# A change to a kernel

A Trainium2 kernel in raw Bass. Each change is traced through the code before it is run; then its result is given, and at the end why.

## The inputs

From the reference program:

~~~python
D_MODEL = 1024
BATCH = 1
SEQ = 1024
DEPTH = 1
N_MIXERS = 4
GROUP_W = D_MODEL // N_MIXERS
D_MIX = N_MIXERS * GROUP_W
NORM_EPS = 1e-6
POOL_WINDOWS = (2, 4, 8, 16)
POOL_CG = GROUP_W // 4
HEAD_DIM = 64
ATT_HEADS = GROUP_W // HEAD_DIM
ATT_KV_HEADS = 2
ATT_WINDOW = 128
ATT_BLOCK = 128
CONV_W = 3
RWKV_HEAD = 64
RWKV_HEADS = GROUP_W // RWKV_HEAD
LORA_W = 32
LORA_A = 32
LORA_V = 32
LORA_G = 64
RWKV_GN_EPS = 64e-5
N_A = GROUP_W
N_B = (ATT_HEADS + 2 * ATT_KV_HEADS) * HEAD_DIM
N_C = 3 * GROUP_W
N_D = 3 * GROUP_W + LORA_W + LORA_A + LORA_G
N_IN = N_A + N_B + N_C + N_D
N_GROUPS = 4
EXP_PER_GROUP = 8
N_EXPERTS = N_GROUPS * EXP_PER_GROUP
TOP_K_IN_GROUP = 2
D_EXPERT = 128
kernel_name = 'hybrid_parallel_heads_hmoe'
~~~

The reference program's inputs, by name, type and shape:

~~~text
x: float32 [1, 1024, 1024]
c: float32 [1, 1024]
w_ada: float32 [1, 1024, 6144]
b_ada: float32 [1, 6144]
norm1_g: float32 [1, 1024]
norm2_g: float32 [1, 1024]
w_in: float32 [1, 1024, 2432]
w_out: float32 [1, 1024, 1024]
pool_w: float32 [1, 4, 64, 64]
pool_scale: float32 [1, 256]
attn_sinks: float32 [1, 4]
conv_w: float32 [1, 3, 256]
rwkv_mu: float32 [1, 896]
rwkv_w0: float32 [1, 256]
rwkv_w2: float32 [1, 32, 256]
rwkv_a0: float32 [1, 256]
rwkv_a2: float32 [1, 32, 256]
rwkv_g2: float32 [1, 64, 256]
rwkv_k_k: float32 [1, 256]
rwkv_k_a: float32 [1, 256]
rwkv_r_k: float32 [1, 256]
rwkv_ln_g: float32 [1, 256]
rwkv_ln_b: float32 [1, 256]
rwkv_v0: float32 [0, 256]
rwkv_v1: float32 [0, 256, 32]
rwkv_v2: float32 [0, 32, 256]
moe_w_grp: float32 [1, 1024, 4]
moe_b_grp: float32 [1, 4]
moe_w_exp: float32 [1, 1024, 32]
moe_b_exp: float32 [1, 32]
moe_w_gate: float32 [1, 32, 1024, 128]
moe_w_up: float32 [1, 32, 1024, 128]
moe_w_down: float32 [1, 32, 128, 1024]
final_g: float32 [1024]
~~~

## The kernel

This version passes the check below. Parts that the changes do not touch are left out, as marked.

~~~python
from contextlib import ExitStack
import numpy as np
import concourse.bass as bass
from concourse import mybir
F32 = mybir.dt.float32
I32 = mybir.dt.int32
U32 = mybir.dt.uint32
ALU = mybir.AluOpType
ACT = mybir.ActivationFunctionType
AX = mybir.AxisListType
ds = bass.ds
P = 128
D = 1024
T = 1024
KD = D // P
NT = T // P
HD = 64
CH = 64
PAD = 16
TW = T + PAD
EPS = 1e-6
GN_EPS = 64e-5
E = 32
# ... lines 24 to 32 left out
B_R, B_K, B_V, B_LORA, B_POOL, B_Q, B_KEY, B_VAL, B_BG, B_CG, B_XI = 0, 2, 4, 6, 7, 9, 11, 12, 13, 15, 17
NB = 19
ORDER = [B_Q, B_Q + 1, B_KEY, B_VAL, B_POOL, B_POOL + 1, *range(B_BG, NB), *range(B_R, B_POOL)]
N_ATT, N_POOL, N_CONV = 4, 6, 12
MIXED = range(N_CONV, NB)
SLOT0 = 5
COL_POOL, COL_ATT, COL_CONV, COL_RWKV = 0, 256, 768, 1536
ZB = 7
R_ADA, R_G1, R_G2, R_MU, R_W0, R_A0, R_KK, R_KA, R_RK, R_LNG, R_LNB, R_PS, R_CW, NR = \
    0, 48, 56, 64, 71, 73, 75, 77, 79, 81, 83, 85, 87, 93
M_SH1, M_SC1, M_GT1, M_SH2, M_SC2, M_GT2 = 0, 8, 16, 24, 32, 40
# ... lines 44 to 48 left out
class Chain:
    def __init__(self, eng, sem):
        self.eng, self.sem, self.base, self.n, self.loop = eng, sem, 0, 0, None
    def at(self):
        return self.base + self.n if self.loop is None else self.loop[0] * self.loop[1] + (self.base + self.n)
    def note(self, ins):
        ins.then_inc(self.sem, 1)
        self.n += 1
    def wait(self):
        self.eng.wait_ge(self.sem, self.at())
    def step(self, ins):
        self.note(ins)
        self.wait()
# ... lines 62 to 67 left out
def build(nc, w, out):
    ctx = ExitStack()
    with ctx:
        def sb(name, shape, dt=F32):
            return ctx.enter_context(nc.sbuf_tensor(name, shape, dt))
        def sem(name):
            return ctx.enter_context(nc.semaphore(name))
        PS = [ctx.enter_context(nc.psum_tensor(f"bank{i}", [P, 512], F32)) for i in range(8)]
        xn2_d = nc.dram_tensor("xn2_d", [T, D], F32, kind="Internal")
        y_d = nc.dram_tensor("y_d", [2 * T, D], F32, kind="Internal")
        REG_P = sb("REG_P", [P, NB * TW])
        REG_W = sb("REG_W", [P, 15360])
        REG_Y = sb("REG_Y", [P, 8192])
        def area(reg, at, *shape):
            n = int(np.prod(shape))
            v = reg[:, at:at + n]
            names = "abcd"[:len(shape)]
            if len(shape) > 1:
                v = v.rearrange(f"p ({' '.join(names)}) -> p {' '.join(names)}", **dict(zip(names, shape)))
            return v, at + n
# ... lines 88 to 95 stand in the diff
        yT = REG_Y[:, :].rearrange("p (k t) -> p k t", k=KD)
        qz, o = area(REG_W, A_ATT, 4, P)
        vs, o = area(REG_W, o, 2 * P)
# ... lines 99 to 101 left out
        ptT, _ = area(REG_Y, 7 * T, 4, 2, P)
        pm1, o = area(REG_Y, 4 * T, TW)
        pm2, o = area(REG_Y, o, TW)
# ... lines 105 to 111 stand in the diff
        Lc, o = area(REG_W, o, 2, W2)
        Lm, o = area(REG_W, o, 2, W2)
# ... lines 114 to 119 left out
        KR, o = area(REG_W, o, 2, 2, W2)
# ... lines 121 to 132 left out
        vt_, o = area(REG_P, o, 2, 4 * HD)
        wk, o = area(REG_P, o, 8, 2, HD)
        uz, o = area(REG_P, o, 8, 2, HD)
        ab, o = area(REG_P, o, 8, 2, HD)
        ak, o = area(REG_P, o, 8, 2, HD)
# ... lines 138 to 144 left out
        wo_b, _ = area(REG_P, NB * TW - 2 * D, 2, D)
# ... lines 146 to 149 left out
        x1, o = area(REG_P, 0, NT, D)
# ... lines 151 to 158 left out
        for reg, at in places:
# ... lines 160 to 169 left out
        fg, o = area(REG_Y, o, D)
# ... lines 171 to 175 left out
        tii, o = area(REG_Y, o, 2, 2 * NT)
        tii = tii.bitcast(I32)
# ... lines 178 to 185 stand in the diff
        for name, shape in (("ga", (NT, GROUPS)), ("gb", (NT, GROUPS)), ("goh", (NT, GROUPS)), ("xm", (NT, E)), ("ky", (NT, E)),
# ... lines 187 to 192 left out
        for name in ("gm", "gi", "gp", "m1", "i1", "m2", "i2", "e2", "q1", "q2", "b1", "b2", "c1", "c2", "g1", "g2"):
# ... lines 194 to 200 stand in the diff
        ones = sb("ones", [P, P])
        msk = sb("msk", [P, 2, CH])
# ... lines 203 to 209 left out
        rc16 = sb("rc16", [P, 2, PAD])
        cnti = sb("cnti", [P, PAD], I32)
        mhalf = sb("mhalf", [P, 8])
        prow = sb("prow", [NR, P])
        pc = sb("pc", [P, NR])
# ... lines 215 to 221 left out
        mod = sb("mod", [P, 48])
        s1 = sb("s1", [P, KD])
        s2 = sb("s2", [P, KD])
# ... lines 225 to 230 stand in the diff
        nm = sb("nm", [P, 4])
# ... lines 232 to 237 left out
        S = sb("S", [P, 5, 2, HD])
# ... lines 239 to 249 left out
        def mskb():
# ... lines 251 to 265 stand in the diff
                 "w_ops w_tok w_tka w_abp w_ab w_akp w_ak w_bl w_x1 w_xp w_xa w_xta w_t1p w_t1 w_x2p w_x2t w_w1p w_w1 w_uzp w_uz "
                 "w_rgp w_G w_re w_pre w_hp w_S w_yp w_y w_mean w_yc w_bonp w_bon w_yT "
                 "wo_ld xr_ld op_ps op_x1 op_xn op_tp op_ta op_td op_lg op_lgd "
# ... lines 269 to 284 stand in the diff
        wo_v = v["w_out"].rearrange("l (k p) n -> (l p) k n", p=P)
# ... lines 286 to 289 left out
        def _(sp):
            def row(n, r, k):
                return sp.dma_start(prow[r:r + k, :], v[n])
            sp.dma_start(cc[:, :], v["c"].rearrange("b (p k) -> (b p) k", k=KD)).then_inc(s["ld_c"], 16)
# ... lines 294 to 312 stand in the diff
                    for n in range(2):
                        c0 = COL_ATT + (b - B_Q + 2 * n) * HD
                        sp.dma_start(win[:, u, :, n * HD:(n + 1) * HD], win_v[:, :, c0:c0 + HD]).then_inc(s_win[u], 16)
# ... lines 316 to 322 left out
                else:
# ... lines 324 to 329 stand in the diff
                h = 64 * (g % 2)
                sp.dma_start(pw[h:h + 64, g // 2, h:h + 64], v["pool_w"][0, g]).then_inc(s["ld_misc"], 16)
            sp.dma_start(lor[0:32, :], v["rwkv_w2"][0]).then_inc(s["ld_misc"], 16)
# ... lines 333 to 341 stand in the diff
            sp.dma_start(wr[:, :, GROUPS:], v["moe_w_exp"].rearrange("l (k p) n -> (l p) k n", p=P)).then_inc(s["ld_misc"], 16)
            for i in range(2):
                sp.dma_start(gtb[:, i], v["b_ada"][:, (2 + 3 * i) * D:(3 + 3 * i) * D].to_broadcast([P, D])).then_inc(s["ld_misc"], 16)
            sp.wait_ge(s["acc_ready"], 4)
            for i in range(2, NB):
                sp.wait_ge(s["proj_ps"], i - 1)
                load_win(i)
                for h in range(2 * (i - 4), 2 * (i - 4) + 2) if 4 <= i < 12 else ():
                    if h >= 2:
                        sp.wait_ge(s["acb_ready"], h - 1)
                    sp.dma_start(adb[:, h % 2], ada_v[:, :, 2048 + h * 256:2304 + h * 256]).then_inc(s_ada[h % 2], 16)
            sp.wait_ge(s["w_go"], 1)
            sp.dma_start(wo_a, wo_v[:, 0:KD - 2]).then_inc(s["wo_ld"], 16)
            sp.dma_start(wo_b, wo_v[:, KD - 2:]).then_inc(s["wo_ld"], 16)
            sp.wait_ge(s["w_yT"], TURNS)
            for j in range(NT):
                sp.dma_start(x1[:, j], xd[j * P:(j + 1) * P, :]).then_inc(s["xr_ld"], 16)
# ... lines 359 to 372 left out
            sp.dma_start(fg, v["final_g"].rearrange("(o n) -> o n", o=1).to_broadcast([P, D])).then_inc(s["xr_ld"], 16)
# ... lines 374 to 382 left out
            with sp.Fori(0, n_ov) as i:
                sp.wait_ge(s["ov_go"], i + 1)
                e = sp.value_load(eid_view(i), min_val=0, max_val=E - 1)
                load_expert(0, e, s["ov_w"])
            sp.wait_ge(s["f_go"], 1)
            for j in range(NT):
                for n in range(2):
# ... lines 390 to 398 stand in the diff
            def keep(o_, in_, pattern, base, cm, op=ALU.is_ge, fill=0.0):
                ch.step(gp.affine_select(out=o_, in_=in_, compare_op=op, fill=fill, base=base, pattern=pattern,
                                         channel_multiplier=cm))
            ch.note(gp.memset(ident[:, :], 0.0))
            ch.note(gp.memset(pw[:, :, :], 0.0))
# ... lines 404 to 414 stand in the diff
                b = 1 << l
                half = lmf[:, l, :].rearrange("p (n h b) -> p n h b", h=2, b=b)[:, :, 1, :]
# ... lines 417 to 434 left out
            for c in range(2):
                ch.step(gp.tensor_copy(rc16[:, c, :], cnti[:, :]))
                for h in range(2):
                    rows = rc16[64 * h:64 * h + 64, c, :]
                    ch.step(gp.tensor_scalar(rows, rows, float(2 << (2 * c + h)), None, ALU.min))
# ... lines 440 to 451 stand in the diff
            gp.wait_ge(s["pad_ready"], 1)
            gp.wait_ge(s["rt_c"], 1)
            ch.step(gp.memset(pm1[:, 0:PAD], 0.0))
            ch.step(gp.memset(pm2[:, 0:PAD], 0.0))
            for c in range(2):
                u = pT[:, B_POOL + c]
                src, dst, steps = u, pm1, 2 + 2 * c
                for n in range(steps):
# ... lines 460 to 467 left out
                    src, dst = dst, (pm2 if dst is pm1 else pm1)
                gp.tensor_tensor(pmd[:, c, :], pmd[:, c, :], u[:, PAD:], ALU.subtract).then_inc(s["pool_d"], 1)
            gp.wait_ge(s["prm_ready"], 1)
            gp.wait_ge(s["proj_act"], N_CONV)
# ... lines 472 to 548 left out
                    gp.sem_inc(s["ov_go"], 1)
            gp.wait_ge(s_sc[0], 16 * E // 2)
            n_ov = gp.value_load(idy[0:1, 0:1], min_val=1, max_val=OVT)
            with gp.Fori(0, n_ov) as i:
# ... lines 553 to 562 left out
                gp.sem_inc(s["ov_go"], 1)
            gp.wait_ge(s_sc[1], 16 * E // 2)
            gp.sem_inc(s["f_go"], 1)
# ... lines 566 to 568 left out
        def _(pe):
            def mm(o_, l, r, start=True, stop=True):
                return pe.matmul(o_, l, r, start=start, stop=stop, skip_group_check=True)
            def columns(out_, sums, n):
# ... lines 573 to 598 stand in the diff
                    pe.wait_ge(s["proj_dve"], done)
# ... lines 600 to 605 stand in the diff
            def scores(nb):
# ... lines 607 to 645 left out
            def sums(nb, gates):
                pe.wait_ge(s["acb_ready"], nb * 2 + 2)
                pe.wait_ge(s["att_v"], nb + 1)
                if gates:
                    last = mm(PS[6][:, :], ones[:, :], acb.rearrange("p a b -> p (a b)"))
# ... lines 651 to 658 stand in the diff
            project(0, 32 * 4, 5, lambda: (flip_probs(0, 0), sums(1, True)))
            def beside(g, u, gates):
# ... lines 661 to 688 left out
            def hb(h):
                return slice(64 * (h % 2), 64 * (h % 2) + 64)
            def cr(c):
                return slice(64 * c, 64 * c + 64)
# ... lines 693 to 721 left out
            def norm_flip(k):
                pe.wait_ge(s["w_nrp"], k)
                pe.transpose(PS[4][0:8, P:2 * P], nrp[:, :], ident[:, :]).then_inc(s["w_nrt"], 1)
# ... lines 725 to 734 left out
            def mean_sums(m):
# ... lines 736 to 738 left out
                mm(PS[5][:, :], bones[:, :], yb.rearrange("p a t -> p (a t)")).then_inc(s["w_mean"], 1)
            def flip_in(bank, src, count):
                for n in range(2):
                    for p in range(2):
                        last = pe.transpose(PS[bank][:, (2 * n + p) * P:(2 * n + p + 1) * P], src(p, slice(n * P, (n + 1) * P)),
# ... lines 744 to 758 stand in the diff
                        last = mm(PS[bank][cr(c), h * wide:(h + 1) * wide], left[cr(c), n * 4 + h, :], right(n * 4 + h, cr(c)))
                last.then_inc(s[done], 1)
            def turn(m):
# ... lines 762 to 821 left out
                for n in range(2):
# ... lines 823 to 844 stand in the diff
                    wait("w_G", 2, c + 1)
                    wait("w_re", 2, c + 1)
                    for n in range(2):
                        for h in range(4):
                            i, at = n * 4 + h, (n * 2 + h // 2) * HD
                            o_ = PS[2 + c][hb(h), at:at + HD]
                            mm(o_, bt[cr(c), n, h * HD:(h + 1) * HD], uz[cr(c), i, 0, :], n == 0 and h < 2, False)
                            last = mm(o_, kt[cr(c), n, h * HD:(h + 1) * HD], vt_[cr(c), n, h * HD:(h + 1) * HD], False, False)
                    last.then_inc(s["w_pre"], 1)
                if more:
                    norm_back(front_norm(m + 1))
                wait("w_pre", 4, 4)
                for n in range(2):
                    for c in range(2):
# ... lines 859 to 861 left out
                        for h in range(4):
                            at = (n * 2 + h // 2) * HD
                            last = mm(PS[2 + c][hb(h), at:at + HD], G[hb(h), n, c, h // 2, :], S[hb(h), i % 5, h // 2, :], False, True)
                        last.then_inc(s["w_hp"], 1)
                        for h in range(4):
                            at = (n * 2 + h // 2) * HD
# ... lines 868 to 962 left out
        def _(act):
            def fn(o_, i_, f=ACT.Copy, **kw):
                return act.activation(o_, i_, f, **kw)
# ... lines 966 to 984 stand in the diff
                    pT[:, ds(blk, 1), PAD:PAD + 512].rearrange("p o t -> p (o t)")
                if blk is None and i in MIXED:
                    b = ORDER[i]
                    fn(dst, PS[2 * par][:, :], scale=om[:, b:b + 1]).then_inc(s["proj_act"], 1)
                else:
                    fn(dst, PS[2 * par][:, :]).then_inc(s["proj_act"], 1)
            def queries(nb):
# ... lines 992 to 994 left out
                at = slice(nb * P + PAD - P * (1 - k0), nb * P + PAD + P) if isinstance(nb, int) else ds(nb * P + (PAD - P), 2 * P)
# ... lines 996 to 1001 left out
                fn(vs[:, k0 * P:], pT[:, B_VAL, at]).then_inc(s["att_q"], 1)
            def values(nb, par):
                k0 = 1 if isinstance(nb, int) and nb == 0 else 0
                act.wait_ge(s["att_vps"], nb + 1)
                fn(vt[:, par, k0:, :], PS[6][:, k0 * P:256].rearrange("p (a b) -> p a b", b=P)).then_inc(s["att_v"], 1)
            def exps(nb, par):
# ... lines 1008 to 1011 left out
                fn(es[:, :], es[:, :], ACT.Exp).then_inc(s["att_p"], 1)
            def flipped(nb):
                k0 = 1 if isinstance(nb, int) and nb == 0 else 0
                act.wait_ge(s["att_tp"], nb + 1)
# ... lines 1016 to 1024 stand in the diff
                queries(n)
                projected(SLOT0 - 1 + n, n)
# ... lines 1027 to 1049 left out
            def squash(m):
# ... lines 1051 to 1058 left out
                for p in range(2):
                    last = fn(sq[:, p], pT[:, B_K + p, PAD + m * W2:PAD + (m + 1) * W2], ACT.Square,
                              scale=pc[:, R_KK + p:R_KK + p + 1])
                last.then_inc(s["w_sq"], 1)
            def rates(m):
                for i, (dst, done) in enumerate(((lw, "w_th"), (aa, "w_tha"))):
                    act.wait_ge(s["w_lora"], 3 * m + i + 1)
                    for p in range(2):
                        last = fn(dst[:, p], PS[6 + i][:, p * W2:(p + 1) * W2], ACT.Tanh, scale=0.5,
                                  bias=hp[:, 2 * i + p:2 * i + p + 1])
# ... lines 1069 to 1080 left out
            def turn(m):
# ... lines 1082 to 1116 left out
                for i in range(4):
                    n, c = i // 2, i % 2
                    wait("w_hp", 4, i + 1)
                    for p in range(2):
                        at = (n * 2 + p) * HD
# ... lines 1122 to 1134 left out
            def modulated(dst, j, count, tr, done, bank=4):
                act.wait_ge(s[tr], count)
                for k in range(4):
                    last = fn(dst[:, k, :], PS[bank][:, k * P:(k + 1) * P], ACT.Identity, scale=s2[:, k:k + 1],
                              bias=mod[:, M_SH2 + k:M_SH2 + k + 1])
# ... lines 1140 to 1154 left out
            def hidden(e, par, pre="m_", free=True):
# ... lines 1156 to 1158 left out
                fn(th[:, par, :], PS[2 + par][:, 0:P], ACT.Tanh, scale=0.5).then_inc(s[pre + "th"], 1)
# ... lines 1160 to 1168 left out
                hidden(i + E, 0, free=False)
# ... lines 1170 to 1177 stand in the diff
            tt, ts, stt = dve.tensor_tensor, dve.tensor_scalar, dve.scalar_tensor_tensor
# ... lines 1179 to 1182 left out
            ch.step(ts(ct[:, :], ct[:, :], 0.5, 0.5, ALU.mult, ALU.add))
            ch.step(tt(cc[:, :], cc[:, :], ct[:, :], ALU.mult))
# ... lines 1185 to 1209 stand in the diff
            ch.note(ts(hp[:, 0:4], pc[:, R_W0:R_W0 + 4], 0.5, None, ALU.mult))
            ch.note(ts(hp[:, 4:6], pc[:, R_KA:R_KA + 2], 0.5, None, ALU.mult))
            ch.note(ts(hp[:, 6:8], pc[:, R_KA:R_KA + 2], -0.5, 1.0, ALU.mult, ALU.add))
# ... lines 1213 to 1230 stand in the diff
                    pT[:, ds(blk, 1), PAD + 512:PAD + 1024].rearrange("p o t -> p (o t)")
                if blk is not None or i not in MIXED:
                    dve.tensor_copy(dst, PS[2 * par + 1][:, :]).then_inc(s["proj_dve"], 1)
# ... lines 1234 to 1237 left out
                dve.wait_ge(s["proj_act"], i + 1)
                lo, hi = pT[:, b, PAD + 1:PAD + 513], pT[:, b, PAD + 513:PAD + T]
                stt(lo, PS[2 * par][:, :], mu, lo, ALU.mult, ALU.add)
                stt(hi, PS[2 * par + 1][:, 0:511], mu, hi, ALU.mult, ALU.add).then_inc(s["proj_dve"], 1)
# ... lines 1242 to 1245 left out
            def softmax(nb, par):
# ... lines 1247 to 1256 left out
                ts(nm[:, :], mx[:, :], -1.0, None, ALU.mult).then_inc(s["att_nm"], 1)
# ... lines 1258 to 1263 left out
            def flipped(nb):
                k0 = 1 if isinstance(nb, int) and nb == 0 else 0
# ... lines 1266 to 1278 stand in the diff
                if not isinstance(n, int) or n >= 1:
                    dve.wait_ge(s["mod2_ps"], n)
                for par in range(2):
                    dve.wait_ge(s_ada[par], loads)
                    summed(acb[:, par], adb[:, par], "acb_ready")
            def gate_columns(n):
                dve.wait_ge(s["mod2_ps"], n + 1)
                dst = gtb[:, n // 6, (n % 2) * 512:(n % 2 + 1) * 512]
                tt(dst, dst, PS[6][:, :], ALU.add).then_inc(s["mod2_ready"], 1)
            def mod_columns(n):
                dve.wait_ge(s["mod2_ps"], n + 1)
                tt(mod[:, ds(n * 4 + 16, 4)], PS[6][:, 0:4], pc[:, ds(n * 4 + 16, 4)], ALU.add).then_inc(s["mod2_ready"], 1)
# ... lines 1291 to 1509 left out
            ch.step(dve.tensor_reduce(q["gp"], rt["gb"], AX.X, ALU.add))
# ... lines 1511 to 1534 left out
            def step(f):
                for n, side in enumerate(sides):
                    ch.note(f(n, *side))
                ch.wait()
# ... lines 1539 to 1577 left out
            def hidden(e, par, pre="m_", free=True):
# ... lines 1579 to 1582 left out
                stt(ac[:, par, :], a1[:, par, :], 0.5, PS[2 + par][:, P:2 * P], ALU.mult, ALU.mult).then_inc(s[pre + "act"], 1)
            def result(e, par, pre="m_", free=None):
                dve.wait_ge(s[pre + "dn"], e + 1)
                if free is not None:
                    dve.wait_ge(s_sc[par], free)
# ... lines 1588 to 1592 left out
            for e in range(E):
                if e + 1 < E:
                    modulated(xt[:, (e + 1) % 2], e + 2, "m_tx", "m_xd", 1)
                hidden(e, e % 2, free=e >= 2)
# ... lines 1597 to 1608 stand in the diff
                dve.wait_ge(s_w[j], 48 * (E // RING) + 32)
# ... lines 1610 to 1622 stand in the diff
def kernel(**inputs):
# ... lines 1624 to 1637 left out
~~~

## The check

Each version is built for the chip and then run in the instruction-level simulator with its race detector on. The run must end, and the outputs must be finite and agree with the reference within bounds. A version can fail by a data race, a semaphore race, a deadlock, NaN or inf, wrong values, a read of memory that it has not written, or a refusal by the build. The simulator fills memory that was never written with NaN and refuses most reads of bytes that still belong to an earlier tile. The race detector takes semaphore waits and drains, with what follows from them, as order. Queue order serves between TensorE's matmuls and transposes, except in the row-tile case below; on another engine it does not order a compute instruction's write after an earlier compute instruction's read, whatever the distance. It also counts as data races, when nothing orders them, two engines on one PSUM bank and 32-partition quadrant, reads included; two matmuls from different row tiles of one tiling mode into one bank and quadrant; and two Pool instructions in which different Q7 cores both read or both write the same 16 partitions, the cores being counted from each operand's start partition. A wait on an engine's compute instruction covers its earlier compute instructions. Most reads of SBUF or PSUM bytes last written under another tensor's name are refused, padding included.

## Change 1, to the kernel above

~~~diff
--- before.py
+++ after.py
@@ -88,8 +88,8 @@
         pT = REG_P[:, :].rearrange("p (b t) -> p b t", b=NB)
         hT, o = area(REG_W, 0, KD, T)
         A_ATT = o
-        xin, o = area(REG_W, o, 2, D)
-        xn, o = area(REG_W, o, 2, D)
+        xsq, o = area(REG_W, o, 2, D)
+        xin, _ = area(REG_Y, 0, NT, D)
         A_WIN = 15360 - 2 * KD * P
         win, _ = area(REG_W, A_WIN, 2, KD, P)
         ada, _ = area(REG_P, 0, 4, KD, 512)
@@ -105,7 +105,12 @@
         acb, o = area(REG_Y, o, 2, 256)
         assert o <= 7 * T
         adb, _ = area(REG_P, 0, 2, KD, 256)
-        acc, _ = area(REG_Y, 0, 4, 512)
+        acc, o = area(REG_P, 4 * KD * 512, 4, 512)
+        mskf, o = area(REG_P, o, 2, P)
+        lmf, o = area(REG_P, o, 6, P)
+        disti, o = area(REG_P, o, 2 * P)
+        disti = disti.bitcast(I32)
+        assert o <= NB * TW
         pmd = yT[:, 0:2, :]
         W2 = 2 * P
         lw, o = area(REG_W, 0, 2, W2)
@@ -178,8 +183,6 @@
         rowf, o = area(REG_Y, o, 2 * NT)
         gatef, o = area(REG_Y, o, 2 * NT)
         assert o <= 8192 - D
-        disti, _ = area(REG_W, 0, 2 * P)
-        disti = disti.bitcast(I32)
         cmp_, _ = area(REG_Y, 2 * D + 2 * NT * CAP, E * OVT)
         o = NT * D + 3 * SLOT
         rt = {"cmp": cmp_}
@@ -194,7 +197,6 @@
             small[name], o = area(REG_P, o, NT)
         assert o <= NB * TW
         yab = [area(REG_W, j * 2 * D, 2, D)[0] for j in range(NT - 1)] + [area(REG_P, NT * D, 2, D)[0]]
-        fo, _ = area(REG_P, NT * D + 2 * D, 2, D)
         ident = sb("ident", [P, P])
         bones = sb("bones", [P, P])
         tri = sb("tri", [P, P])
@@ -225,6 +227,8 @@
         hp = sb("hp", [P, 8])
         brk = sb("brk", [P, 2, P])
         gtb = sb("gtb", [P, 2, D])
+        diag = sb("diag", [P, 2, P])
+        b0 = sb("b0", [P, 2])
         ss = sb("ss", [P, 2])
         rs = sb("rs", [P, 2])
         mx = sb("mx", [P, 4])
@@ -251,15 +255,13 @@
             return msk[:, :, :].rearrange("p a t -> p (a t)").unsqueeze(1).to_broadcast([P, 4, 2 * CH])
         def identb(n):
             return identq[:, :].unsqueeze(1).to_broadcast([P, n, CH])
-        mskf, o = area(REG_Y, 2 * T, 2, P)
-        lmf, _ = area(REG_Y, o, 6, P)
         v = {n: w[n] for n in w}
         xd = v["x"].rearrange("b t d -> (b t) d")
         outd = out.rearrange("b t d -> (b t) d")
         names = ("ld_c ld_prm ld_misc const_ready sel_ready chain_pool chain_dve  "
                  "prm_t prm_ready silu_t mod1_ps mod1_ready mod2_ps mod2_ready "
-                 "ss_ready ms_ready rstd_ready xn_ready hT_tr hT_act hT_dve "
-                 "proj_ps proj_act proj_dve pad_ready acc_ready acb_ready "
+                 "ss_ready ms_ready rstd_ready xn_ready hT_tr hT_act hT_dve sh_ps sh_ready b0_ready "
+                 "proj_k proj_ps proj_act proj_dve pad_ready acc_ready acb_ready "
                  "att_q att_qk att_vps att_v  att_nm att_p att_pn att_tp att_tpa att_tpd att_o att_y "
                  "pool_d pool_ps pool_y conv_y  "
                  "w_go w_tanh w_lora w_th w_tha w_sg w_gg w_L w_exp w_sq w_ss w_nrm w_nrp w_nrt w_nrT w_nrb w_nbu "
@@ -269,16 +271,16 @@
                  "rt_pos  rt_hot rt_tab rt_ld rt_n "
                  " m_tx m_xa m_xd m_gu m_th m_act m_dn m_yd "
                  "ov_w ov_g ov_sc "
-                 "rt_c rt_e1 rt_e2 rt_oh f_go ov_go att_zero f_x2 f_o").split()
+                 "rt_c rt_e1 rt_e2 rt_oh f_go ov_go f_x2 f_o").split()
         s = {n: sem(n) for n in names}
         s_ada = [sem(f"ld_ada{i}") for i in range(4)]
-        s_x = [sem(f"ld_x{i}") for i in range(2)]
+        s_x = [sem(f"ld_x{i}") for i in range(NT // 2)]
         s_win = [sem(f"ld_win{i}") for i in range(2)]
         s_w = [sem(f"ld_expert{i}") for i in range(RING)]
         s_gx = [sem(f"gathered{i}") for i in range(2)]
         s_sc = [sem(f"scattered{i}") for i in range(2)]
         s_st = [sem(f"st_xn2_{i}") for i in range(2)]
-        s_fo = [sem(f"st_out{i}") for i in range(2)]
+        s_fo = sem("st_out")
         block = ctx.enter_context(nc.Block())
         ada_v = v["w_ada"].rearrange("l (p k) n -> (l p) k n", k=KD)
         win_v = v["w_in"].rearrange("l (k p) n -> (l p) k n", p=P)
@@ -294,19 +296,19 @@
             def load_ada(b):
                 sp.dma_start(ada[:, b], ada_v[:, :, b * 512:(b + 1) * 512]).then_inc(s_ada[b], 16)
             def load_x(j):
-                sp.dma_start(xin[:, j % 2], xd[j * P:(j + 1) * P, :]).then_inc(s_x[j % 2], 16)
+                sp.dma_start(xin[:, 2 * j:2 * j + 2], xd[2 * j * P:2 * (j + 1) * P, :].rearrange("(n p) d -> p n d", p=P))                    .then_inc(s_x[j], 16)
             load_x(0)
-            load_ada(0)
+            load_ada(2)
             load_x(1)
-            load_ada(1)
             rows = [("b_ada", R_ADA, 48), ("norm1_g", R_G1, 8), ("norm2_g", R_G2, 8), ("rwkv_mu", R_MU, 7),
                     ("rwkv_w0", R_W0, 2), ("rwkv_a0", R_A0, 2), ("rwkv_k_k", R_KK, 2), ("rwkv_k_a", R_KA, 2),
                     ("rwkv_r_k", R_RK, 2), ("rwkv_ln_g", R_LNG, 2), ("rwkv_ln_b", R_LNB, 2), ("pool_scale", R_PS, 2)]
             for name, r, k in rows:
                 sp.dma_start(prow[r:r + k, :], v[name].rearrange("l (r n) -> (l r) n", n=P)).then_inc(s["ld_prm"], 16)
             sp.dma_start(prow[R_CW:R_CW + 6, :], v["conv_w"].rearrange("l c (r n) -> (l c r) n", n=P)).then_inc(s["ld_prm"], 16)
-            load_ada(2)
             load_ada(3)
+            load_x(2)
+            load_x(3)
             def load_win(i):
                 b, u = ORDER[i], i % 2
                 if B_Q <= b < B_KEY:
@@ -324,6 +326,8 @@
                     c0 = COL_CONV + (b - B_BG) * P
                 sp.dma_start(win[:, u], win_v[:, :, c0:c0 + P]).then_inc(s_win[u], 32)
             load_win(0)
+            load_ada(0)
+            load_ada(1)
             load_win(1)
             sp.wait_ge(s["const_ready"], 1)
             for g in range(4):
@@ -333,9 +337,6 @@
             sp.dma_start(lor[32:64, :], v["rwkv_a2"][0]).then_inc(s["ld_misc"], 16)
             sp.dma_start(lor[64:128, :], v["rwkv_g2"][0]).then_inc(s["ld_misc"], 16)
             sp.dma_start(sink[:, :], v["attn_sinks"].to_broadcast([P, 4])).then_inc(s["ld_misc"], 16)
-            for j in range(2, NT):
-                sp.wait_ge(s["xn_ready"], j - 1)
-                load_x(j)
             sp.dma_start(rbias[:, 0:GROUPS], v["moe_b_grp"].to_broadcast([P, GROUPS])).then_inc(s["ld_misc"], 16)
             sp.dma_start(rbias[:, GROUPS:], v["moe_b_exp"].to_broadcast([P, E])).then_inc(s["ld_misc"], 16)
             sp.dma_start(wr[:, :, 0:GROUPS], v["moe_w_grp"].rearrange("l (k p) n -> (l p) k n", p=P)).then_inc(s["ld_misc"], 16)
@@ -390,9 +391,8 @@
                     sp.dma_start(yab[j][:, n], y_d[n * T + j * P:n * T + (j + 1) * P, :]).then_inc(s_w[j], 16)
             for j in range(NT):
                 sp.wait_ge(s["f_o"], j + 1)
-                sp.dma_start(outd[j * P:(j + 1) * P, :], fo[:, j % 2]).then_inc(s_fo[j % 2], 16)
-            for n in range(2):
-                sp.wait_ge(s_fo[n], 16 * NT // 2)
+                sp.dma_start(outd[j * P:(j + 1) * P, :], yab[j][:, 0]).then_inc(s_fo, 16)
+            sp.wait_ge(s_fo, 16 * NT)
         @block.gpsimd
         def _(gp):
             ch = Chain(gp, s["chain_pool"])
@@ -404,11 +404,19 @@
             ch.note(gp.memset(bones[:, :], 0.0))
             ch.step(gp.memset(ones[:, :], 1.0))
             keep(ident[:, :], ident[:, :], [[-1, P]], 0, 1, ALU.not_equal, 1.0)
+            ch.note(gp.memset(bones[0:64, 0:64], 1.0))
+            ch.step(gp.memset(bones[64:P, 64:P], 1.0))
             gp.memset(mhalf[:, :], -0.5).then_inc(s["const_ready"], 1)
+            gp.wait_ge(s["const_ready"], 1)
+            def power(out_, in_, n, ready, done, count):
+                gp.wait_ge(s[ready], count)
+                gp.tensor_tensor(out_, in_, mhalf[:, 0:n], ALU.pow).then_inc(s[done], 1)
+            def rstd(j):
+                power(rs[:, j % 2:j % 2 + 1], ss[:, j % 2:j % 2 + 1], 1, "ms_ready", "rstd_ready", j + 1)
+            for j in range(NT):
+                rstd(j)
             keep(tri[:, :], ones[:, :], [[1, P]], -1, -1)
             keep(mskf[:, 1, :], ones[:, :], [[1, P]], 0, -1)
-            ch.note(gp.memset(bones[0:64, 0:64], 1.0))
-            ch.step(gp.memset(bones[64:P, 64:P], 1.0))
             ch.step(gp.tensor_copy(mskf[:, 0, :], tri[:, :]))
             ch.step(gp.memset(lmf, 0.0))
             for l in range(6):
@@ -440,12 +448,7 @@
             gp.memset(S[:, 0], 0.0)
             ch.note(gp.iota(out_row[:, :], pattern=[[P, 2 * NT]], base=0, channel_multiplier=1))
             gp.memset(tbl[:, :, :], OOB).then_inc(s["sel_ready"], 1)
-            def power(out_, in_, n, ready, done, count):
-                gp.wait_ge(s[ready], count)
-                gp.tensor_tensor(out_, in_, mhalf[:, 0:n], ALU.pow).then_inc(s[done], 1)
-            for j in range(NT):
-                power(rs[:, j % 2:j % 2 + 1], ss[:, j % 2:j % 2 + 1], 1, "ms_ready", "rstd_ready", j + 1)
-            gp.wait_ge(s["acc_ready"], 4)
+            gp.wait_ge(s["sh_ps"], 1)
             gp.memset(pT[:, ZB:, 0:PAD], 0.0).then_inc(s["pad_ready"], 1)
             gp.wait_ge(s["proj_act"], N_POOL)
             gp.wait_ge(s["proj_dve"], N_POOL)
@@ -573,26 +576,59 @@
                 for q in range(n):
                     last = mm(out_[:, q:q + 1], sums[:, q * P:(q + 1) * P], ones[:, 0:1])
                 return last
-            pe.wait_ge(s["sel_ready"], 1)
-            pe.wait_ge(s["ld_prm"], 16 * 13)
-            pe.transpose(PS[7][:, 0:NR], prow[:, :], ident[0:NR, 0:NR]).then_inc(s["prm_t"], 1)
-            for b in range(4):
-                pe.wait_ge(s["acc_ready"], b + 1)
-                last = columns(PS[6][:, 4 * b:4 * b + 4], acc[:, b], 4)
-            last.then_inc(s["mod1_ps"], 1)
-            for j in range(NT):
+            def x_columns(j):
                 pe.wait_ge(s["xn_ready"], j + 1)
                 if j >= 2:
                     pe.wait_ge(s["hT_act"], j - 1)
                     pe.wait_ge(s["hT_dve"], j - 1)
                 for k in range(KD):
-                    last = pe.transpose(PS[2 * (j % 2) + k // 4][:, (k % 4) * P:(k % 4 + 1) * P],
-                                        xn[:, j % 2, k * P:(k + 1) * P], ident[:, :])
+                    last = mm(PS[2 * (j % 2) + k // 4][:, (k % 4) * P:(k % 4 + 1) * P], xin[:, j, k * P:(k + 1) * P],
+                              diag[:, j % 2, :])
                 last.then_inc(s["hT_tr"], 1)
-            pe.wait_ge(s["hT_act"], NT)
-            pe.wait_ge(s["hT_dve"], NT)
-            pe.wait_ge(s["mod1_ready"], 1)
-            def project(par, loads, done, mid=None):
+            pe.wait_ge(s["const_ready"], 1)
+            for j in range(4):
+                x_columns(j)
+            pe.wait_ge(s["ld_prm"], 16 * 13)
+            pe.transpose(PS[7][:, 0:NR], prow[:, :], ident[0:NR, 0:NR]).then_inc(s["prm_t"], 1)
+            pe.wait_ge(s["acc_ready"], 1)
+            columns(PS[6][:, 8:12], acc[:, 2], 4)
+            x_columns(4)
+            x_columns(5)
+            pe.wait_ge(s["acc_ready"], 2)
+            columns(PS[6][:, 12:16], acc[:, 3], 4).then_inc(s["mod1_ps"], 1)
+            x_columns(6)
+            x_columns(7)
+            def first_block():
+                pe.wait_ge(s_win[0], 32)
+                pe.wait_ge(s["hT_act"], NT)
+                pe.wait_ge(s["hT_dve"], NT)
+                for k in range(KD):
+                    pe.wait_ge(s["hT_act" if k % 2 else "hT_dve"], NT + k // 2 + 1)
+                    for h in range(2):
+                        last = mm(PS[h][:, :], win[:, 0, k, :], hT[:, k, h * 512:(h + 1) * 512], k == 0, k == KD - 1)
+                    last.then_inc(s["proj_k"], 1)
+            def shift_columns():
+                for b in range(2):
+                    pe.wait_ge(s["acc_ready"], b + 3)
+                    last = columns(PS[7][:, 4 * b:4 * b + 4], acc[:, b], 4)
+                last.then_inc(s["sh_ps"], 1)
+            def shifted_out(i):
+                pe.wait_ge(s["sh_ready"], 1)
+                for k in range(KD):
+                    last = mm(PS[6 - i][:, 0:1], win[:, i, k, :], mod[:, M_SH1 + k:M_SH1 + k + 1], k == 0, k == KD - 1)
+                last.then_inc(s["proj_ps"], 1)
+            def second_block():
+                pe.wait_ge(s_win[1], 32)
+                for k in range(KD):
+                    if k == 3:
+                        shift_columns()
+                    if k == 5:
+                        shifted_out(0)
+                    for h in range(2):
+                        last = mm(PS[2 + h][:, :], win[:, 1, k, :], hT[:, k, h * 512:(h + 1) * 512], k == 0, k == KD - 1)
+                    last.then_inc(s["proj_k"], 1)
+                shifted_out(1)
+            def project(par, loads, done, mid=None, shifted=False):
                 pe.wait_ge(s_win[par], loads)
                 if done is not None:
                     pe.wait_ge(s["proj_act"], done)
@@ -600,6 +636,8 @@
                 for k in range(KD):
                     if k == KD // 2 and mid is not None:
                         mid()
+                    if shifted:
+                        pe.wait_ge(s["hT_act" if k % 2 else "hT_dve"], NT + KD // 2 + k // 2 + 1)
                     for h in range(2):
                         last = mm(PS[2 * par + h][:, :], win[:, par, k, :], hT[:, k, h * 512:(h + 1) * 512], k == 0, k == KD - 1)
                 last.then_inc(s["proj_ps"], 1)
@@ -651,8 +689,11 @@
                 else:
                     last = columns(PS[6][:, 0:4], acb.rearrange("p a b -> p (a b)"), 4)
                 last.then_inc(s["mod2_ps"], 1)
-            for i in range(SLOT0):
-                project(i % 2, 32 * (i // 2 + 1), i - 1 if i >= 2 else None)
+            first_block()
+            second_block()
+            for i in range(2, SLOT0):
+                project(i % 2, 32 * (i // 2 + 1), i - 1, shifted=i == 2)
+            pe.wait_ge(s["sel_ready"], 1)
             scores(0)
             project(1, 32 * 3, 4, lambda: sums(0, True))
             scores(1)
@@ -744,15 +785,15 @@
                                             ident[:, :])
                 last.then_inc(s["w_tok"], 1)
             def pairs(left, m, done):
-                for q in range(2):
-                    for n in range(2):
-                        for hh in range(2):
-                            for c in range(2):
-                                h, tk = 2 * hh + q, slice(n * P + CH * c, n * P + CH * c + CH)
-                                at = (n * 2 + hh) * P
-                                last = mm(PS[q][cr(c), at:at + P].rearrange("p (a t) -> p a t", a=2),
-                                          left[hb(h), hh, tk], KR[hb(h), hh, :, tk])
-                    last.then_inc(s[done], 1)
+                for n in range(2):
+                    for hh in range(2):
+                        at = (n * 2 + hh) * P
+                        for c, q in ((0, 0), (1, 1), (1, 0), (0, 1)):
+                            h, tk = 2 * hh + q, slice(n * P + CH * c, n * P + CH * c + CH)
+                            last = mm(PS[q][cr(c), at:at + P].rearrange("p (a t) -> p a t", a=2),
+                                      left[hb(h), hh, tk], KR[hb(h), hh, :, tk])
+                            if n == 1 and hh == 1 and (c, q) in ((1, 0), (0, 1)):
+                                last.then_inc(s[done], 1)
             def blocks(bank, n, left, right, done, wide=HD):
                 for h in range(4):
                     for c in range(2):
@@ -823,22 +864,30 @@
                     wait("w_xta", 10, 8 + n + 1)
                     blocks(n, n, xT, lambda i, r: wk[r, i].rearrange("p a d -> p (a d)"), "w_uzp", P)
                 wait("w_uz", 2, 2)
-                for c in range(2):
-                    for n in range(2):
-                        for h in range(4):
-                            i, at = n * 4 + h, (n * 2 + h // 2) * HD
-                            mm(PS[2 + c][hb(h), at:at + HD], uz[cr(c), i, 1, :], ab[cr(c), i, 1, :])
+                quads = ((0, 0), (1, 1), (0, 1), (1, 0))
+                for n in range(2):
+                    for hh in range(2):
+                        at = (n * 2 + hh) * HD
+                        for c, q in quads:
+                            h, i = 2 * hh + q, n * 4 + 2 * hh + q
                             last = mm(PS[2 + c][hb(h), 256 + at:256 + at + HD], uz[cr(c), i, 1, :],
                                       bt[cr(c), n, h * HD:(h + 1) * HD])
-                    last.then_inc(s["w_rgp"], 1)
-                for c in range(2):
-                    for n in range(2):
-                        for h in range(4):
-                            i, at = n * 4 + h, (n * 2 + h // 2) * HD
-                            o_ = PS[c][hb(h), at:at + HD]
-                            mm(o_, uz[cr(c), i, 0, :], ab[cr(c), i, 1, :], n == 0 and h < 2, False)
-                            last = mm(o_, vt_[cr(c), n, h * HD:(h + 1) * HD], ak[cr(c), i, 1, :], False, False)
-                    last.then_inc(s["w_pre"], 1)
+                        for c, q in quads:
+                            h, i = 2 * hh + q, n * 4 + 2 * hh + q
+                            last = mm(PS[2 + c][hb(h), at:at + HD], uz[cr(c), i, 1, :], ab[cr(c), i, 1, :])
+                            if n == 1 and hh == 1 and (c, q) in quads[2:]:
+                                last.then_inc(s["w_rgp"], 1)
+                for n in range(2):
+                    for hh in range(2):
+                        at = (n * 2 + hh) * HD
+                        for c, q in quads:
+                            h, i = 2 * hh + q, n * 4 + 2 * hh + q
+                            mm(PS[c][hb(h), at:at + HD], uz[cr(c), i, 0, :], ab[cr(c), i, 1, :], n == 0 and hh == 0, False)
+                        for c, q in quads:
+                            h, i = 2 * hh + q, n * 4 + 2 * hh + q
+                            last = mm(PS[c][hb(h), at:at + HD], vt_[cr(c), n, h * HD:(h + 1) * HD], ak[cr(c), i, 1, :], False, False)
+                            if n == 1 and hh == 1 and (c, q) in quads[2:]:
+                                last.then_inc(s["w_pre"], 1)
                 if more:
                     norm_flip(front_norm(m + 1))
                 for c in range(2):
@@ -966,19 +1015,26 @@
             act.wait_ge(s["ld_c"], 16)
             fn(ct[:, :], cc[:, :], ACT.Tanh, scale=0.5).then_inc(s["silu_t"], 1)
             def square(j):
-                act.wait_ge(s_x[j % 2], 16 * (j // 2 + 1))
-                fn(xn[:, j % 2], xin[:, j % 2], ACT.Square, accum_out=ss[:, j % 2:j % 2 + 1]).then_inc(s["ss_ready"], 1)
+                act.wait_ge(s_x[j // 2], 16)
+                if j >= 2:
+                    act.wait_ge(s["rstd_ready"], j - 1)
+                fn(xsq[:, j % 2], xin[:, j], ACT.Square, accum_out=ss[:, j % 2:j % 2 + 1]).then_inc(s["ss_ready"], 1)
             square(0)
             square(1)
-            act.wait_ge(s["mod1_ready"], 1)
             for j in range(NT):
-                act.wait_ge(s["hT_tr"], j + 1)
-                for k in range(4):
-                    last = fn(hT[:, k, j * P:(j + 1) * P], PS[2 * (j % 2)][:, k * P:(k + 1) * P], ACT.Identity,
-                              scale=s1[:, k:k + 1], bias=mod[:, M_SH1 + k:M_SH1 + k + 1])
-                last.then_inc(s["hT_act"], 1)
                 if j + 2 < NT:
                     square(j + 2)
+                act.wait_ge(s["hT_tr"], j + 1)
+                fn(hT[:, 0:4, j * P:(j + 1) * P], PS[2 * (j % 2)][:, :].rearrange("p (k t) -> p k t", k=4)).then_inc(s["hT_act"], 1)
+            act.wait_ge(s["mod1_ready"], 1)
+            act.wait_ge(s["hT_act"], NT)
+            act.wait_ge(s["hT_dve"], NT)
+            for k in range(1, KD, 2):
+                fn(hT[:, k], hT[:, k], scale=s1[:, k:k + 1]).then_inc(s["hT_act"], 1)
+            act.wait_ge(s["sh_ready"], 1)
+            for k in range(1, KD, 2):
+                act.wait_ge(s["proj_k"], KD + k + 1)
+                fn(hT[:, k], hT[:, k], ACT.Identity, bias=mod[:, M_SH1 + k:M_SH1 + k + 1]).then_inc(s["hT_act"], 1)
             def projected(i, par, blk=None):
                 act.wait_ge(s["proj_ps"], i + 1)
                 dst = pT[:, ORDER[i], PAD:PAD + 512] if blk is None else \
@@ -1016,9 +1072,11 @@
                 fn(ptT[:, 0:2, k0:, :], PS[4][:, :].rearrange("p (h a b) -> p h a b", h=2, b=P)[:, :, k0:, :])\
                     .then_inc(s["att_tpa"], 1)
             act.wait_ge(s["pad_ready"], 1)
-            for i in range(N_ATT):
+            for i in range(2):
+                act.wait_ge(s["b0_ready"], i + 1)
+                fn(pT[:, ORDER[i], PAD:PAD + 512], PS[2 * i][:, :], ACT.Identity, bias=b0[:, i:i + 1]).then_inc(s["proj_act"], 1)
+            for i in range(2, N_ATT):
                 projected(i, i % 2)
-            act.wait_ge(s["att_zero"], 1)
             act.wait_ge(s["proj_dve"], N_ATT)
             act.wait_ge(s["proj_act"], N_ATT)
             for n in range(2):
@@ -1170,8 +1228,8 @@
             for j in range(NT):
                 act.wait_ge(s["f_x2"], j + 1)
                 if j >= 2:
-                    act.wait_ge(s_fo[j % 2], 16 * (j // 2))
-                fn(fo[:, j % 2], x1[:, j], ACT.Square, accum_out=ss[:, j % 2:j % 2 + 1]).then_inc(s["ss_ready"], 1)
+                    act.wait_ge(s["rstd_ready"], 2 * NT + j - 1)
+                fn(yab[j][:, 1], x1[:, j], ACT.Square, accum_out=ss[:, j % 2:j % 2 + 1]).then_inc(s["ss_ready"], 1)
         @block.vector
         def _(dve):
             ch = Chain(dve, s["chain_dve"])
@@ -1185,25 +1243,35 @@
             def mean_square(j, phase):
                 dve.wait_ge(s["ss_ready"], phase * NT + j + 1)
                 ts(ss[:, j % 2:j % 2 + 1], ss[:, j % 2:j % 2 + 1], 1.0 / D, EPS, ALU.mult, ALU.add).then_inc(s["ms_ready"], 1)
-            def normed(j):
+            def scaled(j):
                 mean_square(j, 0)
                 dve.wait_ge(s["rstd_ready"], j + 1)
-                dve.wait_ge(s_x[j % 2], 16 * (j // 2 + 1))
-                ts(xn[:, j % 2], xin[:, j % 2], rs[:, j % 2:j % 2 + 1], None, ALU.mult).then_inc(s["xn_ready"], 1)
-            def summed(dst, src, done):
+                if j >= 2:
+                    dve.wait_ge(s["hT_tr"], j - 1)
+                ts(diag[:, j % 2], ident[:, :], rs[:, j % 2:j % 2 + 1], None, ALU.mult).then_inc(s["xn_ready"], 1)
+            def columns(j):
+                dve.wait_ge(s["hT_tr"], j + 1)
+                dve.tensor_copy(hT[:, 4:8, j * P:(j + 1) * P], PS[2 * (j % 2) + 1][:, :].rearrange("p (k t) -> p k t", k=4))\
+                    .then_inc(s["hT_dve"], 1)
+            def summed(dst, src, done, beside=()):
                 ch.step(ts(dst, src[:, 0], cc[:, 0:1], None, ALU.mult))
                 for k in range(1, KD):
+                    for at, f in beside:
+                        if at == k:
+                            f()
                     last = stt(dst, src[:, k], cc[:, k:k + 1], dst, ALU.mult, ALU.add)
                     if k < KD - 1:
                         ch.step(last)
                 last.then_inc(s[done], 1)
-            for b in range(4):
-                dve.wait_ge(s_ada[b], 16)
-                summed(acc[:, b], ada[:, b], "acc_ready")
-            dve.wait_ge(s["sel_ready"], 1)
-            dve.reciprocal(rc16[:, :, :], rc16[:, :, :]).then_inc(s["rt_c"], 1)
-            normed(0)
-            normed(1)
+            dve.wait_ge(s["const_ready"], 1)
+            scaled(0)
+            scaled(1)
+            columns(0)
+            columns(1)
+            dve.wait_ge(s_ada[2], 16)
+            summed(acc[:, 2], ada[:, 2], "acc_ready", [(4, lambda: scaled(2)), (6, lambda: scaled(3))])
+            columns(2)
+            columns(3)
             dve.wait_ge(s["prm_t"], 1)
             dve.tensor_copy(pc[:, :], PS[7][:, 0:NR]).then_inc(s["prm_ready"], 1)
             dve.wait_ge(s["prm_ready"], 1)
@@ -1213,18 +1281,36 @@
             ch.note(ts(om[:, :], pc[:, R_MU:R_MU + ZB], -1.0, 1.0, ALU.mult, ALU.add))
             for p in range(2):
                 ch.note(ts(brk[:, p, :], bones[:, :], pc[:, R_RK + p:R_RK + p + 1], None, ALU.mult))
+            dve.wait_ge(s_ada[3], 16)
+            summed(acc[:, 3], ada[:, 3], "acc_ready", [(4, lambda: scaled(4)), (6, lambda: scaled(5))])
+            columns(4)
+            columns(5)
+            scaled(6)
+            scaled(7)
+            columns(6)
             dve.wait_ge(s["mod1_ps"], 1)
-            ch.step(tt(mod[:, 0:16], PS[6][:, 0:16], pc[:, 0:16], ALU.add))
+            ch.step(tt(mod[:, 8:16], PS[6][:, 8:16], pc[:, 8:16], ALU.add))
             stt(s1[:, :], mod[:, M_SC1:M_SC1 + 8], 1.0, pc[:, R_G1:R_G1 + 8], ALU.add, ALU.mult).then_inc(s["mod1_ready"], 1)
+            columns(7)
             dve.wait_ge(s["mod1_ready"], 1)
-            for j in range(NT):
-                dve.wait_ge(s["hT_tr"], j + 1)
-                for k in range(4, KD):
-                    last = ts(hT[:, k, j * P:(j + 1) * P], PS[2 * (j % 2) + 1][:, (k - 4) * P:(k - 3) * P],
-                              s1[:, k:k + 1], mod[:, M_SH1 + k:M_SH1 + k + 1], ALU.mult, ALU.add)
-                last.then_inc(s["hT_dve"], 1)
-                if j + 2 < NT:
-                    normed(j + 2)
+            dve.wait_ge(s["hT_act"], NT)
+            dve.wait_ge(s["hT_dve"], NT)
+            for k in range(0, KD, 2):
+                ts(hT[:, k], hT[:, k], s1[:, k:k + 1], None, ALU.mult).then_inc(s["hT_dve"], 1)
+            for b in range(2):
+                dve.wait_ge(s_ada[b], 16)
+                summed(acc[:, b], ada[:, b], "acc_ready")
+            dve.wait_ge(s["sh_ps"], 1)
+            tt(mod[:, 0:8], PS[7][:, 0:8], pc[:, 0:8], ALU.add).then_inc(s["sh_ready"], 1)
+            dve.wait_ge(s["sh_ready"], 1)
+            for k in range(0, KD, 2):
+                dve.wait_ge(s["proj_k"], KD + k + 1)
+                ts(hT[:, k], hT[:, k], mod[:, M_SH1 + k:M_SH1 + k + 1], None, ALU.add).then_inc(s["hT_dve"], 1)
+            for n in range(2):
+                dve.wait_ge(s["proj_ps"], n + 1)
+                dve.tensor_copy(b0[:, n:n + 1], PS[6 - n][:, 0:1]).then_inc(s["b0_ready"], 1)
+            dve.wait_ge(s["sel_ready"], 1)
+            dve.reciprocal(rc16[:, :, :], rc16[:, :, :]).then_inc(s["rt_c"], 1)
             def projected(i, par, blk=None):
                 dve.wait_ge(s["proj_ps"], i + 1)
                 dst = pT[:, ORDER[i], PAD + 512:PAD + 1024] if blk is None else \
@@ -1266,13 +1352,16 @@
                 dve.wait_ge(s["att_tp"], nb + 1)
                 dve.tensor_copy(ptT[:, 2:4, k0:, :], PS[5][:, :].rearrange("p (h a b) -> p h a b", h=2, b=P)[:, :, k0:, :])\
                     .then_inc(s["att_tpd"], 1)
-            dve.wait_ge(s["xn_ready"], NT)
+            dve.wait_ge(s["ss_ready"], NT)
             dve.wait_ge(s["hT_tr"], NT)
             dve.memset(ptT[:, :, 0, :], 0.0)
             dve.memset(vt[:, 0, 0, :], 0.0)
-            dve.memset(qz, 0.0).then_inc(s["att_zero"], 1)
+            dve.memset(qz, 0.0)
             dve.wait_ge(s["pad_ready"], 1)
-            for i in range(N_ATT):
+            for i in range(2):
+                dve.wait_ge(s["b0_ready"], i + 1)
+                ts(pT[:, ORDER[i], PAD + 512:PAD + 1024], PS[2 * i + 1][:, :], b0[:, i:i + 1], None, ALU.add).then_inc(s["proj_dve"], 1)
+            for i in range(2, N_ATT):
                 projected(i, i % 2)
             dve.wait_ge(s["ld_misc"], 16 * 14)
             def half_blocks(n, loads):
@@ -1597,12 +1686,12 @@
                 if e >= 1:
                     result(e - 1, (e - 1) % 2, free=16 * ((e - 1) // 2) if e >= 3 else None)
             result(E - 1, (E - 1) % 2, free=16 * ((E - 1) // 2))
-            dve.wait_ge(s_sc[0], 16 * E // 2)
             n_ov = dve.value_load(idy[0:1, 0:1], min_val=1, max_val=OVT)
             with dve.Fori(0, n_ov) as i:
                 ch.enter(i, 1)
                 modulated(xt[:, 0], i + (E + 1), "m_tx", "m_xd", 1)
                 hidden(i + E, 0, free=False)
+                dve.wait_ge(s_sc[0], 16 * E // 2)
                 result(i + E, 0)
             dve.wait_ge(s["xr_ld"], 16 * (NT + 1))
             def sums(j):
@@ -1610,13 +1699,14 @@
                 ch.step(tt(x1[:, j], x1[:, j], yab[j][:, 0], ALU.add))
                 tt(x1[:, j], x1[:, j], yab[j][:, 1], ALU.add).then_inc(s["f_x2"], 1)
             sums(0)
+            sums(1)
             for j in range(NT):
-                if j + 1 < NT:
-                    sums(j + 1)
                 mean_square(j, 2)
+                if j + 2 < NT:
+                    sums(j + 2)
                 dve.wait_ge(s["rstd_ready"], 2 * NT + j + 1)
                 dve.wait_ge(s["f_x2"], j + 1)
-                stt(fo[:, j % 2], x1[:, j], rs[:, j % 2:j % 2 + 1], fg, ALU.mult, ALU.mult).then_inc(s["f_o"], 1)
+                stt(yab[j][:, 0], x1[:, j], rs[:, j % 2:j % 2 + 1], fg, ALU.mult, ALU.mult).then_inc(s["f_o"], 1)
 _INS = ["x", "c", "w_ada", "b_ada", "norm1_g", "norm2_g", "w_in", "w_out", "pool_w", "pool_scale", "attn_sinks", "conv_w",
         "rwkv_mu", "rwkv_w0", "rwkv_w2", "rwkv_a0", "rwkv_a2", "rwkv_g2", "rwkv_k_k", "rwkv_k_a", "rwkv_r_k", "rwkv_ln_g",
         "rwkv_ln_b", "moe_w_grp", "moe_b_grp", "moe_w_exp", "moe_b_exp", "moe_w_gate", "moe_w_up", "moe_w_down", "final_g"]
~~~

### Trace

**Step 1. Hunks in order.**
- Areas: `xsq` takes REG_W 8192..10240, `xin` takes all of REG_Y, and `xn` goes. `acc`, `mskf`, `lmf`, `disti` move to the tail of REG_P. `fo` goes; `diag` and `b0` are added.
- Semaphores: `sh_ps sh_ready b0_ready proj_k` are new, `att_zero` goes, `s_x` becomes four, `s_fo` one.
- SP: paired x loads, ada order 2,3,0,1, output from `yab[j][:, 0]`.
- Pool: bones and eight `rstd` move ahead of the masks; the pad memset waits on `sh_ps`.
- PE: `x_columns`, `first_block`, `second_block`, shift columns in PS[7], bias columns in PS[6] and PS[5]; `pairs`, rgp and pre are reordered.
- ACT and DVE: plain copies into hT, then scale, then shift; b0 added for i=0,1.
- Tail: the `s_sc[0]` wait moves into the loop; squares go into `yab[j][:, 1]`.

**Step 2. Areas.** `acc` starts at 4·8·512 = 16384 and ends at 18432; mskf ends at 18688, lmf at 19456, disti at 19712. NB·TW = 19760, so the assert holds. ada fills 0..16384 with no overlap. xsq ends at 10240, below win at 13312. The two new tensors add about 1 KiB per partition; the full total cannot be formed.

**Step 3. Can the pads or projections overwrite live scratch in REG_P?** The block 18 pad is at 18720, inside lmf, and the block 17 pad at 17680 is inside acc. The pad memset follows `gp.wait_ge(s["sh_ps"], 1)`. PE reaches that increment after `acc_ready` 4 and after reading acc, so ada and acc are finished. For lmf, the later `ch.step(gp.tensor_scalar(rows...` waits on the Pool chain and covers earlier Pool reads. Some mask lines are left out. Projection writes wait on `pad_ready`.

**Step 4. Constants.** `const_ready` follows the stepped ident, ones and bones. PE needs ident and ones, DVE needs ident and bones, and SP needs the pw memset: all are covered. mhalf is covered for Pool by its own wait.

**Step 5. Norm pipeline, j=0,2,7.**
- square(0) waits `s_x[0]` 16. scaled(0) does mean_square, then `rstd_ready` 1, then diag[0]. x_columns(0) gives xinᵀ·diag, which is the scaled transpose, in PS[0] and PS[1].
- j=2: square(2) waits `rstd_ready` 1, so ss[0] was read by Pool. diag[0] is rewritten after `hT_tr` 1. Power 2 overwrites rs[0] after `ms_ready` 3, issued by DVE after scaled(0). PE waits `hT_act` 1 and `hT_dve` 1.
- j=7: square(7) waits 6, diag[1] waits `hT_tr` 6, and banks 2 and 3 wait for 6 copies each.

Every reuse has its wait.

**Step 6. Is there a cycle?** DVE issues scaled(2) and scaled(3) inside the acc[2] sum. These need ACT's j=0 and j=1 trips and two PE groups, both already fed. PE does x_columns(3), then needs `acc_ready` 1, which DVE gives before columns(2). x_columns(4) needs scaled(4), inside the acc[3] sum. That sum needs no later PE work: scaled(5) needs only `hT_tr` 4. scaled(6) needs square(6), issued at ACT j=4 after `rstd_ready` 5; scaled(7) needs square(7), at ACT j=5, after the `hT_tr` 5 copy. PE then has acc_ready 2, mod1_ps, x_columns(6), x_columns(7). No cycle appears. Inside `summed`, the prior `ch.step` has waited before the interposed functions, so dst stays ordered.

**Step 7. Scaling and the first blocks.** DVE scales even k and reaches 8 + k//2 + 1 on `hT_dve`: 9 for k=0, 12 for k=6. ACT does the same for odd k, 9 for k=1, 12 for k=7. Both first waited for 8 of each. `first_block` uses those values exactly. Banks 0 and 1 are free after both counts reach 8.

At k=3 of the second block PE waits acc_ready 4; DVE sums ada 0 and 1 without needing PE. PS[7] held the parameter transpose, read before `prm_ready`, earlier in DVE's order than acc_ready 3. At k=5 `shifted_out(0)` waits `sh_ready`; DVE has `sh_ps` from k=3. These matmuls use banks 7 and 6, not open banks 2 and 3, so their start flags clear no open group's bits.

**Step 8. Shift after use.** DVE and ACT add the shift to hT[:, k] after `proj_k` ≥ 9+k, the second block's k. The first block is earlier in PE order. That wait also orders the in-place read after its own scale. Project 2 asks for 8+4+k//2+1, from 13 to 16, which are the shift increments. Blocks 0 and 1 get Wᵀ·shift from b0, so the values agree.

`proj_ps` 1 comes from `shifted_out(0)`, so SP reloads win[0] only after its last use; win[1] likewise at 2. b0 copies read PS[6] and PS[5] before DVE's proj_dve increments, and project(4) waits those before later attention writes. ACT Copy with a column scale, and Identity with a column bias, are forms the kernel already uses.

**Step 9. Removed `att_zero`.** DVE's qz, vt and ptT memsets precede its `proj_dve` increments, and ACT waits `proj_dve` N_ATT. Before the memsets DVE waits `ss_ready` 8 and `hT_tr` 8: xsq has been written, and xin row 7 under ptT read by both ACT and PE. The Pool's pm1 writes follow sh_ps, after all x_columns.

**Step 10. Row tiles.** In `pairs`, bank q is always fed from rows 64q. The last group's (1,0) closes bank 0 and (0,1) closes bank 1. In rgp and pre the bank follows c, and the row tile is also c. The increments at (0,1), then (1,0), close c=0, then c=1. In pre the start is set at n=0, hh=0 for each (c,q), once per bank and quadrant pair; hh=1 finds clear bits and overwrites, then the vt_ matmuls add. Within each of these loops nothing mixes row tiles in one bank and quadrant.

**Step 11. Expert tail.** `value_load` of idy no longer follows the final `s_sc[0]` count, but result(30) already waited for 14 and result(29) for other scatters, and the gathers preceded them. idy's writer is left out. hidden(E,0) rewrites ac[0]; result(31) waited m_dn 32. The y buffer is written only after the moved wait, whose count of 256 is independent of the loop.

**Step 12. Output.** ACT square j writes `yab[j][:, 1]` after `f_x2` j+1, when DVE has read it. ss[j%2] waits rstd 16+j−1. DVE: sums(0), sums(1), mean_square(0), sums(2): no circular need. stt writes `yab[j][:, 0]` after the f_x2 wait, and rs reuse is ordered by ms_ready. SP waits only for the total of 128 on `s_fo`.

**Step 13. Weighing.** No fault was followed to an end. The riskiest new access is the in-place shift of hT beside the running second block, closed by `dve.wait_ge(s["proj_k"], KD + k + 1)`. Hidden Pool mask lines and the idy writer leave some doubt. The forecast is a pass.

Verdict before the run: it passes the check (chance of passing: 83 in 100).

### Result

The version passed the check. It also gave the right result on a Trainium2 chip.

## Why change 1 passed

A near version failed with a data race:

~~~text
PsumBankConflict: PSUM bank conflict (core 0): DVE READ(bank6) and the earlier PE WRITE(bank6) both use PSUM bank 6, partitions 0-31, and nothing orders them: the earlier instruction is PE instruction #128 and engine DVE is only synchronized with PE instructions through #119.
Prior Instruction I-1224 :  PE Matmult out=[dt.float32@bank6_set+1:[[512, 128], [1, 1]]] in=[dt.float32@mod_set+6:[[48, 128], [1, 1]], dt.float32@REG_W_set+15104:[[15360, 128], [1, 128]]] start_tensor_calc=False stop_tensor_calc=False tile_size=(128, 128) tile_position=(0, 0) 
[cut]
~~~

From that version to this one:

~~~diff
--- before.py
+++ after.py
@@ -616,12 +616,12 @@
                 pe.wait_ge(s["sh_ready"], 1)
                 for k in range(KD):
-                    last = mm(PS[6][:, i:i + 1], win[:, i, k, :], mod[:, M_SH1 + k:M_SH1 + k + 1], k == 0, k == KD - 1)
+                    last = mm(PS[6 - i][:, 0:1], win[:, i, k, :], mod[:, M_SH1 + k:M_SH1 + k + 1], k == 0, k == KD - 1)
                 last.then_inc(s["proj_ps"], 1)
             def second_block():
                 pe.wait_ge(s_win[1], 32)
                 for k in range(KD):
-                    if k == KD // 2:
+                    if k == 3:
                         shift_columns()
-                    if k == KD - 1:
+                    if k == 5:
                         shifted_out(0)
                     for h in range(2):
@@ -1309,5 +1309,5 @@
             for n in range(2):
                 dve.wait_ge(s["proj_ps"], n + 1)
-                dve.tensor_copy(b0[:, n:n + 1], PS[6][:, n:n + 1]).then_inc(s["b0_ready"], 1)
+                dve.tensor_copy(b0[:, n:n + 1], PS[6 - n][:, 0:1]).then_inc(s["b0_ready"], 1)
             dve.wait_ge(s["sel_ready"], 1)
             dve.reciprocal(rc16[:, :, :], rc16[:, :, :]).then_inc(s["rt_c"], 1)
~~~

The easiest place to break was the pair of bias columns. `shifted_out(0)` raises `proj_ps` to 1, and DVE may then run `tensor_copy(b0[:, n:n + 1], PS[6 - n][:, 0:1])` for n=0. PE meanwhile goes on to `shifted_out(1)` with no wait on that copy. `PS[6 - i][:, 0:1]` keeps it right: PE's second column goes to bank 5 while DVE reads bank 6, and the n=1 copy waits for `proj_ps` 2. Both copies come before DVE's first `proj_dve` increment. `project(2)` waits for that increment, so later PE writes to banks 5 and 6 follow the copies.

The near version put both columns in bank 6. Its message names a PE matmul writing `bank6_set+1`, with `mod_set+6` and `REG_W_set+15104`. Since `win[:, 1]` starts at 14336 and 768 = 6·128, this is the k=6 matmul of `shifted_out(1)`. DVE was synchronized through #119, likely the last matmul of `shifted_out(0)`: two block matmuls and seven bias matmuls later is #128. The DVE read is likely the n=0 copy.

The deciding rule, in the message and in the PSUM page of the Trainium skill, is that bank and 32-partition quadrant count, so different columns do not help. The near version on a chip: not run.

The trace in hindsight. The forecast was right. Steps 7 and 8 came nearest: step 7 put the shift columns and the first bias column in banks 7 and 6, and step 8 named PS[6] and PS[5] for the two bias columns and ordered their copies before later writes. Neither asked whether `shifted_out(1)` runs beside the first copy, the risk that the bank split removes.

Step 11 is false at "result(30) already waited for 14": at e=31 the argument is `16 * ((e - 1) // 2)` = 240, which is 15 scatters on `s_sc[0]`.

Steps 3 and 11 rested partly on left-out lines, the Pool mask code and the writer of `idy`; step 2 left the space total open. The pass settles these doubts for the simulator and build, and the chip run gave the right result.

To carry over. When an added PE result is handed to DVE while PE goes straight on to a second such result, check that the second is in another PSUM bank or waits for the read; another column of the same bank and quadrant still conflicts.
